# Attention output path: softmax normalisation moved into the probability transpose, with the value product formed directly in transposed layout

A Trainium2 kernel in raw Bass, reviewed for correctness before it was run.

## The reference

~~~python
import jax, jax.numpy as jnp
from jax import lax
import numpy as np
D_MODEL = 1024
BATCH = 1
SEQ = 512
DEPTH = 2
GRID_W = 64
CTX_LEN = 256
HEAD_DIM = 64
A_HEADS = 8
A_KV_HEADS = 2
C_HEADS = 8
C_KV_HEADS = 2
WINDOW = 128
BLOCK = 128
BRANCH_WIDTH = A_HEADS * HEAD_DIM
B_WIDTH = BRANCH_WIDTH
CONV_W = 3
N_BRANCH = 3
N_MOD = 6
ROPE_THETA = 10000.0
PEER_HEADS = 8
N_KEYS = 128
N_EXPERTS = N_KEYS * N_KEYS
PEER_TOPK = 16
PEER_QDIM = 256
PEER_BLOCK = 128
IN_COLS = (A_HEADS + 2 * A_KV_HEADS + C_HEADS + 2 * C_KV_HEADS) * HEAD_DIM + 3 * B_WIDTH + N_BRANCH * D_MODEL
DEEPNORM_ALPHA = (2 * DEPTH) ** 0.25
DEEPNORM_BETA = (8 * DEPTH) ** -0.25
LN_EPS = 1e-6
RMS_EPS = 1e-6
NEG_INF = -1e30
ATTN_SCALE = HEAD_DIM ** -0.5
kernel_name = 'hybrid_dit_gqa_conv_swa_peer'
def _in_splits():
    sizes = (A_HEADS * HEAD_DIM, A_KV_HEADS * HEAD_DIM, A_KV_HEADS * HEAD_DIM,
             C_HEADS * HEAD_DIM, C_KV_HEADS * HEAD_DIM, C_KV_HEADS * HEAD_DIM,
             B_WIDTH, B_WIDTH, B_WIDTH, N_BRANCH * D_MODEL)
    return [int(v) for v in np.cumsum(sizes)[:-1]]
def layer_norm(x, g, b):
    xf = x.astype(jnp.float32)
    mu = jnp.mean(xf, axis=-1, keepdims=True)
    xc = xf - mu
    var = jnp.mean(xc * xc, axis=-1, keepdims=True)
    return (xc * lax.rsqrt(var + LN_EPS) * g + b).astype(x.dtype)
def rms_norm(x, g):
    xf = x.astype(jnp.float32)
    return (xf * lax.rsqrt(jnp.mean(xf * xf, axis=-1, keepdims=True) + RMS_EPS) * g).astype(x.dtype)
def modulate(x, shift, scale):
    return x * (1 + scale) + shift
def axial_rope(n_tok):
    rows = n_tok // GRID_W
    row = jnp.repeat(jnp.arange(rows, dtype=jnp.int32), GRID_W)
    col = jnp.tile(jnp.arange(GRID_W, dtype=jnp.int32), rows)
    quarter = HEAD_DIM // 4
    inv_freq = ROPE_THETA ** (-jnp.arange(quarter, dtype=jnp.float32) / quarter)
    ang = jnp.stack([row, col], axis=-1).astype(jnp.float32)[..., None] * inv_freq
    return jnp.cos(ang), jnp.sin(ang)
def apply_rope(x, cos, sin):
    xr = x.astype(jnp.float32).reshape(*x.shape[:-1], 2, 2, HEAD_DIM // 4)
    x1, x2 = xr[..., 0, :], xr[..., 1, :]
    c = cos[None, :, None]
    s = sin[None, :, None]
    out = jnp.stack([x1 * c - x2 * s, x2 * c + x1 * s], axis=-2)
    return out.reshape(x.shape).astype(x.dtype)
def to_blocks(x):
    b, l = x.shape[:2]
    return jnp.moveaxis(x.reshape(b, l // BLOCK, BLOCK, *x.shape[2:]), 1, 0)
def from_blocks(x):
    nb, b = x.shape[:2]
    return jnp.moveaxis(x, 0, 1).reshape(b, nb * BLOCK, *x.shape[3:])
def dense_gqa(q, k, v, sink_g=None):
    s = jnp.einsum('bqkgd,bskd->bkgqs', q, k).astype(jnp.float32) * ATTN_SCALE
    if sink_g is not None:
        s_sink = jnp.broadcast_to(sink_g.astype(jnp.float32)[None, :, :, None, None], s.shape[:-1] + (1,))
        p = jax.nn.softmax(jnp.concatenate([s, s_sink], axis=-1), axis=-1)[..., :-1]
    else:
        p = jax.nn.softmax(s, axis=-1)
    return jnp.einsum('bkgqs,bskd->bqkgd', p.astype(v.dtype), v)
def banded_attention(q, k, v, k_ctx, v_ctx, sink_g):
    s_len = q.shape[1]
    pad = ((0, 0), (BLOCK, BLOCK), (0, 0), (0, 0))
    def band(t):
        tb = to_blocks(jnp.pad(t, pad))
        return jnp.concatenate([tb[:-2], tb[1:-1], tb[2:]], axis=2)
    valid = jnp.pad(jnp.ones((s_len,), jnp.bool_), (BLOCK, BLOCK)).reshape(-1, BLOCK)
    valid = jnp.concatenate([valid[:-2], valid[1:-1], valid[2:]], axis=1)
    rel = jnp.arange(3 * BLOCK)[None, :] - BLOCK - jnp.arange(BLOCK)[:, None]
    in_win = jnp.abs(rel) <= WINDOW
    n_loc = 3 * BLOCK
    n_ctx = k_ctx.shape[1]
    def blk(args):
        qb, kb, vb, vmask = args
        s_loc = jnp.einsum('bqkgd,bskd->bkgqs', qb, kb).astype(jnp.float32) * ATTN_SCALE
        s_loc = jnp.where(in_win & vmask[None, :], s_loc, NEG_INF)
        s_ctx = jnp.einsum('bqkgd,bskd->bkgqs', qb, k_ctx).astype(jnp.float32) * ATTN_SCALE
        s_sink = jnp.broadcast_to(sink_g.astype(jnp.float32)[None, :, :, None, None], s_ctx.shape[:-1] + (1,))
        p = jax.nn.softmax(jnp.concatenate([s_loc, s_ctx, s_sink], axis=-1), axis=-1).astype(vb.dtype)
        return (jnp.einsum('bkgqs,bskd->bqkgd', p[..., :n_loc], vb)
                + jnp.einsum('bkgqs,bskd->bqkgd', p[..., n_loc:n_loc + n_ctx], v_ctx))
    out = lax.map(blk, (to_blocks(q), band(k), band(v), valid))
    return from_blocks(out)
def short_conv(xb, gb, gc, w):
    z = gc * xb
    half = CONV_W // 2
    zp = jnp.pad(z, ((0, 0), (half, half), (0, 0)))
    n = z.shape[1]
    y = sum(w[i] * zp[:, i:i + n] for i in range(CONV_W))
    return gb * y
def merge_branches(ya, yb, yc, gate_logits, w_branch, w_out):
    gates = jax.nn.sigmoid(gate_logits).reshape(*gate_logits.shape[:-1], N_BRANCH, D_MODEL)
    m = sum(gates[..., i, :] * (y @ w_branch[i]) for i, y in enumerate((ya, yb, yc)))
    return m @ w_out
def token_mixer(h_lat, h_ctx, w_in, q_g, k_g, conv_w, sink, w_branch, w_out, cos, sin, need_ctx):
    bsz, s_len, _ = h_lat.shape
    c_len = h_ctx.shape[1]
    g_a = A_HEADS // A_KV_HEADS
    g_c = C_HEADS // C_KV_HEADS
    splits = _in_splits()
    def heads(t, n):
        return t.reshape(*t.shape[:-1], n, HEAD_DIM)
    qa, ka, va, qc, kc, vc, xb, gb, gc, glog = jnp.split(h_lat @ w_in, splits, axis=-1)
    qa_x, ka_x, va_x, qc_x, kc_x, vc_x, xb_x, gb_x, gc_x, glog_x = jnp.split(h_ctx @ w_in, splits, axis=-1)
    qa = apply_rope(rms_norm(heads(qa, A_HEADS), q_g), cos, sin).reshape(bsz, s_len, A_KV_HEADS, g_a, HEAD_DIM)
    ka = apply_rope(rms_norm(heads(ka, A_KV_HEADS), k_g), cos, sin)
    va = heads(va, A_KV_HEADS)
    ka_x = rms_norm(heads(ka_x, A_KV_HEADS), k_g)
    va_x = heads(va_x, A_KV_HEADS)
    k_all = jnp.concatenate([ka_x, ka], axis=1)
    v_all = jnp.concatenate([va_x, va], axis=1)
    ya = from_blocks(lax.map(lambda qb: dense_gqa(qb, k_all, v_all), to_blocks(qa)))
    ya = ya.reshape(bsz, s_len, A_HEADS * HEAD_DIM)
    sink_g = sink.reshape(C_KV_HEADS, g_c)
    qc = apply_rope(heads(qc, C_HEADS), cos, sin).reshape(bsz, s_len, C_KV_HEADS, g_c, HEAD_DIM)
    kc = apply_rope(heads(kc, C_KV_HEADS), cos, sin)
    vc = heads(vc, C_KV_HEADS)
    kc_x = heads(kc_x, C_KV_HEADS)
    vc_x = heads(vc_x, C_KV_HEADS)
    yc = banded_attention(qc, kc, vc, kc_x, vc_x, sink_g).reshape(bsz, s_len, C_HEADS * HEAD_DIM)
    yb = short_conv(xb, gb, gc, conv_w)
    y_lat = merge_branches(ya, yb, yc, glog, w_branch, w_out)
    if need_ctx:
        qa_x = rms_norm(heads(qa_x, A_HEADS), q_g).reshape(bsz, c_len, A_KV_HEADS, g_a, HEAD_DIM)
        ya_x = dense_gqa(qa_x, ka_x, va_x).reshape(bsz, c_len, A_HEADS * HEAD_DIM)
        qc_x = heads(qc_x, C_HEADS).reshape(bsz, c_len, C_KV_HEADS, g_c, HEAD_DIM)
        yc_x = dense_gqa(qc_x, kc_x, vc_x, sink_g).reshape(bsz, c_len, C_HEADS * HEAD_DIM)
        yb_x = short_conv(xb_x, gb_x, gc_x, conv_w)
        y_ctx = merge_branches(ya_x, yb_x, yc_x, glog_x, w_branch, w_out)
    else:
        y_ctx = None
    return y_lat, y_ctx
def peer(h, w_pq, sub_keys, u_tab, v_tab):
    shape = h.shape
    blocks = h.reshape(-1, PEER_BLOCK, D_MODEL)
    half = PEER_QDIM // 2
    def blk(xb):
        q = (xb @ w_pq).reshape(PEER_BLOCK, PEER_HEADS, 2, half)
        s = jnp.einsum('thpd,hpnd->thpn', q, sub_keys).astype(jnp.float32)
        s1, i1 = lax.top_k(s[:, :, 0], PEER_TOPK)
        s2, i2 = lax.top_k(s[:, :, 1], PEER_TOPK)
        cand = (s1[..., :, None] + s2[..., None, :]).reshape(PEER_BLOCK, PEER_HEADS, PEER_TOPK * PEER_TOPK)
        cand_idx = (i1[..., :, None] * N_KEYS + i2[..., None, :]).reshape(PEER_BLOCK, PEER_HEADS, PEER_TOPK * PEER_TOPK)
        top, pos = lax.top_k(cand, PEER_TOPK)
        expert = jnp.take_along_axis(cand_idx, pos, axis=-1)
        g = jax.nn.softmax(top, axis=-1).astype(xb.dtype)
        u = jnp.take(u_tab, expert, axis=0)
        v = jnp.take(v_tab, expert, axis=0)
        a = jax.nn.gelu(jnp.einsum('td,thkd->thk', xb, u), approximate=False) * g
        return jnp.einsum('thk,thkd->td', a, v)
    return lax.map(blk, blocks).reshape(shape)
def setup_inputs(seed: int = 0) -> dict:
    key = jax.random.key(seed)
    ks = jax.random.split(key, 21)
    L = DEPTH
    D = D_MODEL
    def nrm(k, shape, scale):
        return jax.random.normal(k, shape, jnp.float32) * scale
    return {
        'x': nrm(ks[0], (BATCH, SEQ, D), 1.0),
        'c': nrm(ks[1], (BATCH, D), 1.0),
        'ctx': nrm(ks[2], (BATCH, CTX_LEN, D), 1.0),
        'c_ctx': nrm(ks[3], (D,), 1.0),
        'w_mod': nrm(ks[4], (L, D, N_MOD * D), 0.5 * D ** -0.5),
        'b_mod': nrm(ks[5], (L, N_MOD * D), 0.02),
        'w_in': nrm(ks[6], (L, D, IN_COLS), D ** -0.5),
        'q_norm': 1.0 + nrm(ks[7], (L, HEAD_DIM), 0.02),
        'k_norm': 1.0 + nrm(ks[8], (L, HEAD_DIM), 0.02),
        'conv_w': nrm(ks[9], (L, CONV_W, B_WIDTH), CONV_W ** -0.5),
        'sink': nrm(ks[10], (L, C_HEADS), 0.5),
        'w_branch': nrm(ks[11], (L, N_BRANCH, BRANCH_WIDTH, D), DEEPNORM_BETA * BRANCH_WIDTH ** -0.5),
        'w_out': nrm(ks[12], (L, D, D), DEEPNORM_BETA * D ** -0.5),
        'ln1_g': 1.0 + nrm(ks[13], (L, D), 0.02),
        'ln1_b': nrm(ks[14], (L, D), 0.02),
        'w_pq': nrm(ks[15], (L, D, PEER_HEADS * PEER_QDIM), D ** -0.5),
        'sub_keys': nrm(ks[16], (L, PEER_HEADS, 2, N_KEYS, PEER_QDIM // 2), (PEER_QDIM // 2) ** -0.5),
        'u_tab': nrm(ks[17], (L, N_EXPERTS, D), D ** -0.5),
        'v_tab': nrm(ks[18], (L, N_EXPERTS, D), DEEPNORM_BETA * PEER_HEADS ** -0.5),
        'ln2_g': 1.0 + nrm(ks[19], (L, D), 0.02),
        'ln2_b': nrm(ks[20], (L, D), 0.02),
    }
def reference(x, c, ctx, c_ctx, w_mod, b_mod, w_in, q_norm, k_norm, conv_w, sink, w_branch, w_out,
              ln1_g, ln1_b, w_pq, sub_keys, u_tab, v_tab, ln2_g, ln2_b):
    s_len = x.shape[1]
    cos, sin = axial_rope(s_len)
    alpha = DEEPNORM_ALPHA
    for layer in range(DEPTH):
        need_ctx = layer < DEPTH - 1
        mod = (jax.nn.silu(c) @ w_mod[layer] + b_mod[layer])[:, None, :]
        mod_x = jax.nn.silu(c_ctx) @ w_mod[layer] + b_mod[layer]
        sh1, sc1, g1, sh2, sc2, g2 = jnp.split(mod, N_MOD, axis=-1)
        xsh1, xsc1, xg1, xsh2, xsc2, xg2 = jnp.split(mod_x, N_MOD, axis=-1)
        y, y_x = token_mixer(modulate(x, sh1, sc1), modulate(ctx, xsh1, xsc1), w_in[layer],
                             q_norm[layer], k_norm[layer], conv_w[layer], sink[layer],
                             w_branch[layer], w_out[layer], cos, sin, need_ctx)
        x = layer_norm(alpha * x + g1 * y, ln1_g[layer], ln1_b[layer])
        f = peer(modulate(x, sh2, sc2), w_pq[layer], sub_keys[layer], u_tab[layer], v_tab[layer])
        x = layer_norm(alpha * x + g2 * f, ln2_g[layer], ln2_b[layer])
        if need_ctx:
            ctx = layer_norm(alpha * ctx + xg1 * y_x, ln1_g[layer], ln1_b[layer])
            f_x = peer(modulate(ctx, xsh2, xsc2), w_pq[layer], sub_keys[layer], u_tab[layer], v_tab[layer])
            ctx = layer_norm(alpha * ctx + xg2 * f_x, ln2_g[layer], ln2_b[layer])
    return x
_drawn_inputs = setup_inputs
def setup_inputs(seed=0):
    import zlib
    import numpy as np
    out = dict(_drawn_inputs(seed))
    spreads = {}
    factors = {'ctx': 8.0, 'c_ctx': 7.128, 'b_mod': 7.952, 'q_norm': 8.0, 'k_norm': 8.0, 'sink': 64.0}
    for name, (base, spread) in spreads.items():
        noise = np.random.default_rng([zlib.crc32(name.encode()), seed]).standard_normal(out[name].shape)
        drawn = base * np.exp(spread * noise) if base else spread * noise
        out[name] = __import__('jax').numpy.asarray(drawn.astype(out[name].dtype))
    for name, factor in factors.items():
        out[name] = (out[name] * factor).astype(out[name].dtype)
    return out
~~~

## The kernel before

This version passed the check below.

Parts that the change does not touch are left out, as marked.

~~~python
from contextlib import ExitStack
import concourse.bass as bass
from concourse import mybir
P = 128
D = 1024
KD = D // P
LAYERS = 2
LAT, CTX = 4, 2
TILES = LAT + CTX
TOK = TILES * P
HD = 64
HEADS = 8
KV = 2
BW = HEADS * HD
BC = BW // P
SCALE = HD ** -0.5
ALPHA = (2 * LAYERS) ** 0.25
EPS = 1e-6
NEG = -1e30
LOWEST = -3.4e38
PH = 8
TOPK = 16
NK = 128
EXPERTS = NK * NK
PAIR = 2 * TOPK
UR, VR = 6, 8
NS = 5
LEAD = 3
LAG = 2
BEHIND = 36
ORDER = [(0, 4), (0, 5), (0, 0), (0, 1), (0, 2), (0, 3), (1, 0), (1, 1), (1, 2), (1, 3)]
FIRST = (0, TILES)
COUNT = (TILES, LAT)
KEYS = [(0, (4, 5)), (0, (0, 1)), (0, (2, 3)), (1, (4, 5)), (1, (0, 1)), (1, (2,)), (1, (3,))]
LATE = 6
QUERIES = [(0, 4, False), (0, 0, False), (0, 2, True), (1, 0, False), (1, 2, True)]
CONVS = [(0, 4, 0, 256, 0), (0, 0, 0, 258, 0), (0, 2, 254, 258, 2), (1, 0, 0, 258, 0), (1, 2, 254, 258, 2)]
BRANCHES = (1, 2, 0)
GROUP_CHUNKS = ((0, 1, 2, 3, 4, 5), (0, 1, 2, 3, 4, 5), (0, 1, 2, 3)) * 2 + ((4, 5), (4, 5))
SPLIT = 6
SH1, SC1, G1, SH2, SC2, G2 = range(6)
MODS = 12
TEAMS = ((0,), (1,), (2, 3), (4, 5), (6, 7), (8, 9))
F32 = mybir.dt.float32
U32 = mybir.dt.uint32
ALU = mybir.AluOpType
ACT = mybir.ActivationFunctionType
AX = mybir.AxisListType.X
T_G1, T_L1G, T_L1B, T_G2, T_L2G, T_L2B, NROWS = 0, 2, 3, 4, 6, 7, 8
E_G2, E_L2G, E_L2B = range(3)
ROWS = ((E_G2, T_G2 + 1, 0), (E_L2G, T_L2G, 0), (E_L2B, T_L2B, 0), (E_G2, T_G2, 0),
# ... lines 52 to 54 left out
def team_of(m):
    g = next(g for g, tiles in enumerate(TEAMS) if m in tiles)
    return g, TEAMS[g].index(m)
def keys_job(j):
    tiles = KEYS[j][1]
    return ([[("xt", j, i)] for i in range(len(tiles))] + [[("kvp", j, part)] for part in range(4)] + [[("kvv", j)]]
            + [[("kvr", j, i)] for i in range(len(tiles))] + [[("kvt", j)]])
def queries_job(j):
    return ([[("qx", j)]] + [[("qp", j, 0, part)] for part in range(4)] + [[("qs", j), ("qp", j, 1, 0)]]
            + [[("qr", j, 0, 0), ("qp", j, 1, 1)], [("qr", j, 0, 1), ("qp", j, 1, 2)], [("qp", j, 1, 3)], [("qt", j, 0)]]
            + [[("qr", j, 1, 0)], [("qr", j, 1, 1)], [("qt", j, 1)]])
def conv_job(j):
    return [[("cv", j, st)] for st in range(16)]
def attention(pairs):
    out = [[] for _ in range(5 * len(pairs) + 4)]
    for i, (m, q) in enumerate(pairs):
        for off, kind in enumerate(("sc", "mx", "ex", "tp", "ev", "va", "yn", "ty", "yc")):
            out[5 * i + off].append((kind, m, q))
    return out
def near_part(*tiles, team=None):
    return [loads_of(*tiles, team=team)] + attention([(m, q) for m in tiles for q in range(4)])
def loads_of(*tiles, team=None):
    return [("iw", m) for m in tiles] + ([("in", team)] if team is not None else [])
def far_part(m):
    return attention([(m, q) for q in range(4, 8)])
def attention_alone(m):
    order = ("sc4 sc5 mx4 ex4 mx5 ex5 tp4 ev4 sc6 mx6 va4 yn4 tp5 ev5 ex6 ty4 yc4 sc7 mx7 va5 yn5 tp6 ev6 ex7 ty5 yc5 "
             "va6 yn6 tp7 ev7 ty6 yc6 va7 yn7 ty7 yc7").split()
    return [[(s[:2], m, int(s[2:]))] for s in order]
def merge_first(g):
    out = []
    tiles = TEAMS[g]
    for e in range(6):
        for part in GROUP_CHUNKS[e]:
            out.append([("gp", g, e, part)])
            if e % 3 and part == 1:
                out[-1] += [("ml", m, e - 1) for m in tiles]
            if part == 4:
                out[-1] += [("sg", m, e) for m in tiles]
        if e % 3 == 2:
# ... lines 95 to 192 left out
ENDS = {"kvt": "kv", "on": "out", "turn": "turn", "hn": "hn", "row": "row", "tab": "tab", "sg": "sg", "ml": "ml", "mt": "mt",
        "ev": "ev", "yc": "yc", "mod": "mod", "qt": "q", "cv": "cv"}
LAST = {"on": 6, "mod": 1, "qt": 1, "cv": 15}
# ... lines 196 to 249 left out
def hybrid_dit_peer(nc, x, ctx, cc, w_mod, b_mod, w_qkv, q_norm, k_norm, conv_w, sink, w_conv, w_gb,
                    w_out, ln, w_pq, sub_keys, u_tab, v_tab, rope_c, rope_s, out):
    with ExitStack() as stack:
        def sb(name, shape, dt=F32):
            return stack.enter_context(nc.sbuf_tensor(name, shape, dt))
        def sem(name):
            return stack.enter_context(nc.semaphore(name))
# ... lines 257 to 324 left out
        AK = 36
        arena = sb("arena", [P, AK * 256])
        def region(kb, *shape):
            n = 1
            for v in shape:
# ... lines 330 to 337 left out
            return v
        xTg = region(0, KD, LAT * P)
        rt = region(18, BW)
        rq = region(20, 2, BW)
        rk = region(24, 2, 2 * P)
        stage = region(26, 2, BW)
        xbs = region(18, BW)
        zb = region(20, 260)
        ycv = region(24, 2 * P)
        ybs = region(26, 2 * P)
        xTt = [region(4 * i, KD, P) for i in range(2)]
        ybt = [region(8 + 2 * i, BC, P) for i in range(2)]
        ynear = [region(16, BC, P), region(12, BC, P)]
        sga = [region(18 + 4 * i, D) for i in range(2)]
        mrow = [region(26 + 4 * i, D) for i in range(2)]
        sg = [region(34, BW), region(14, BW)]
        queries = [region(34, BC, P), region(14, BC, P)]
        yfar = region(16, BC, P)
        mT = region(0, KD, P)
        pr = [region(18, 2, TILES * P), region(0, 2, TILES * P), ur[:, 0:2, 0:TILES * P]]
        pts = [region(24, 2, TILES, P), region(6, 2, TILES, P),
               ur[:, 2:4, 0:TILES * P].rearrange("p h (a b) -> p h a b", b=P)]
        ysb = [region(30, 2, P), region(12, 2, P)]
        xTl = region(0, KD, P)
        rtl = region(4, 2 * P)
        rkl = region(5, 2 * P)
        ps = stack.enter_context(nc.psum_tensor("ps", [P, 8 * BW], F32))
        def bank(b, lo=0, hi=BW):
            return ps[:, b * BW + lo:b * BW + hi]
        def near_scores(b, lo, hi):
            return ps[:, b * BW:(b + 4) * BW].rearrange("p (h n) -> p h n", h=2)[:, :, lo:hi]
        def far_scores(b):
            return bank(b + 1).rearrange("p (h n) -> p h n", h=2)
        xts = nc.dram_tensor("xts", [LAYERS, TILES, P, KD, P], F32).ap()
        qts = nc.dram_tensor("qts", [LAYERS, TILES, P, 2 * BW], F32).ap()
        yts = nc.dram_tensor("yts", [LAYERS, TILES, P, BW], F32).ap()
        def row_of(t):
            return t.partition_broadcast(P)
        s = {n: sem(n) for n in (
            "x_in ctx_in x_re hn_mm far_mm small_in ident_made consts_made c_in c_sig c_silu w_used mod_copied mod_tr mod_done "
            "g1_copied cols_done tab_mm tab_done rb_mm row_mm row_done tx_mm xT_done ksq_done ksd_done v_copied rk_done tk_mm kT_done qsq_done "
            "qsd_done rqa_done tqa_mm qTa_done rqc_done tqc_mm qTc_done xbs_done zb_done "
            "yb_done qn_in qf_in t_in y_in s_mm nm_done p_done pt_mm pts_done pv_mm y_done yt_mm yT_done sg_done "
            "m_evac m_done mt_mm mT_done y_read var_m std_m x_mid ht_mm hT_done hn_done keys_in q_copied "
            "qT_mm qT_copied sc_mm sc_copied top_done exp_done idx_done gate_done it_mm it_done dots_done gelu_done "
            "coef_done ct_mm spread_done v_used f_read var_e std_e x_new x_out pool_turn v_chain a_chain").split()}
        w_in = [sem(f"w_in{k}") for k in range(NS)]
        u_in = [sem(f"u_in{k}") for k in range(UR)]
        v_in = [sem(f"v_in{k}") for k in range(VR)]
        for k in range(len(KEYS)):
            s[f"xsp{k}"] = sem(f"xsp{k}")
        for k in range(len(QUERIES)):
            s[f"qsp{k}"] = sem(f"qsp{k}")
        for k in range(len(CONVS)):
            s[f"ysp{k}"] = sem(f"ysp{k}")
        PLAN = plan()
        USED = chunk_counts(PLAN)
        DONE = number_among(PLAN)
        BEFORE = stages_before(PLAN)
        XT_BEFORE = [sum(len(tiles) for _, tiles in KEYS[:j]) for j in range(len(KEYS) + 1)]
        def job_of(l, t):
            return (next(j for j, (ll, tiles) in enumerate(KEYS) if ll == l and t in tiles),
                    next(j for j, (ll, t0, _) in enumerate(QUERIES) if ll == l and t0 <= t < t0 + 2),
                    next(j for j, c in enumerate(CONVS) if c[0] == l and c[1] <= t < c[1] + 2))
        def kept(j):
            return KEYS[j] != (1, (4, 5))
        def columns(j, i):
# ... lines 405 to 407 left out
            return xTg[:, :, c0:c0 + P]
        def pair_of(m, q):
            return (1 if q < 4 else 0), q % 4, (q % 2 if m == SPLIT and q >= 4 else 0)
        def buffers_of(m, q):
            return 0 if q < 4 else 1 + pair_of(m, q)[2]
        def number(m, q):
            return DONE["sc", m, q] - 1
        def two_at_a_time(m, q):
            return m == SPLIT and q > 4
        def place_of(m, e):
# ... lines 418 to 431 left out
        def _(sp):
# ... lines 433 to 447 left out
            def step(d):
# ... lines 449 to 471 left out
                elif kind == "iw":
# ... lines 473 to 478 left out
                    if team_of(m)[1]:
                        turned_left(d)
                    sp.dma_start(queries[team_of(m)[1]].rearrange("p a b -> p (a b)"), qts[l, t, :, BW:2 * BW]).then_inc(s["qn_in"], 16)
                elif kind == "in":
                    c = BEFORE[d]
# ... lines 484 to 487 left out
                    for i, m in enumerate(TEAMS[d[1]]):
                        l, t = ORDER[m]
                        sp.dma_start(xTt[i], xts[l, t]).then_inc(s["t_in"], 16)
                        sp.dma_start(ybt[i].rearrange("p a b -> p (a b)"), yts[l, t]).then_inc(s["y_in"], 16)
                elif kind == "iq":
                    tiles = TEAMS[d[1]]
                    w.wait_ge("m_evac", DONE["ml", tiles[-1], 4])
                    for i, m in enumerate(tiles):
                        l, t = ORDER[m]
                        sp.dma_start(queries[i].rearrange("p a b -> p (a b)"), qts[l, t, :, 0:BW]).then_inc(s["qf_in"], 16)
                elif kind == "gp":
                    load(w_gb[ORDER[TEAMS[d[1]][0]][0], sum(len(c) for c in GROUP_CHUNKS[:d[2]]) + d[3]])
# ... lines 500 to 539 left out
        def _(pool):
            w = Waits(pool, s)
            nc.gpsimd.memset(ident[:], 1.0).then_inc(s["ident_made"], 1)
            pool.wait_ge(s["ident_made"], 1)
            nc.gpsimd.affine_select(out=ident[:], in_=ident[:], compare_op=ALU.is_equal, fill=0.0, base=0,
# ... lines 545 to 587 left out
        def _(pe):
# ... lines 589 to 592 left out
            def chunk():
# ... lines 594 to 596 left out
                return wring[:, c % NS, :]
            def mm(o, lhsT, rhs, first=True, last=True):
                return nc.tensor.matmul(o, lhsT, rhs, start=first, stop=last, skip_group_check=True)
            def turn(o, src):
                return nc.tensor.transpose(o, src, ident[:])
            def free_banks(d):
                c = BEFORE[d]
                w.wait_ge("kT_done", c["kv"])
                w.wait_ge("qTc_done", c["q"])
                w.wait_ge("yb_done", 4 * c["cv"])
                w.wait_ge("x_mid", c["out"])
                w.wait_ge("hT_done", c["turn"])
                w.wait_ge("hn_done", c["hn"])
                w.wait_ge("mod_done", c["mod"])
                w.wait_ge("row_done", c["row"])
                w.wait_ge("tab_done", c["tab"])
                w.wait_ge("pts_done", c["ev"])
                w.wait_ge("yT_done", c["yc"])
                w.wait_ge("sg_done", c["sg"])
                w.wait_ge("m_evac", c["ml"])
                w.wait_ge("mT_done", c["mt"])
            def mod(b, st):
# ... lines 619 to 633 left out
                else:
                    w.wait_ge("mod_copied", b + 1)
                    w.wait_ge("mod_done", b - 1)
                    turn(bank(base + 2 + e % 2, 0, P), msb[:, e % 2, :]).then_inc(s["mod_tr"], 1)
            def make_table(l):
                b = 4 if l else 0
# ... lines 640 to 714 left out
            def conv(j, st):
# ... lines 716 to 726 left out
                else:
                    w.wait_ge("yb_done", e - 1)
                src = chunk().rearrange("p (a b) -> p a b", b=P)
                for k in range(KD):
                    m = mm(bank((4, 5, 6 + c % 2)[u], 0, n), src[:, k, :], xTg[:, k, lo:lo + n], k == 0, k == KD - 1)
                m.then_inc(s["w_used"], 1)
            def scores(m, q):
# ... lines 734 to 738 left out
                if q == 0:
                    free_banks(("sc", m, q))
                    w.wait_ge("qn_in", 16 * (m if m == SPLIT else TEAMS[team_of(m)[0]][-1]) + 16)
                elif q == 4:
                    free_banks(("sc", m, q))
                    w.wait_ge("qf_in", 16 * TEAMS[team_of(m)[0]][-1] + 16)
                if at:
                    w.wait_ge("f_read", FIRST[1])
                    w.wait_ge("spread_done", PH * FIRST[1] // 2)
                    w.wait_ge("sc_copied", PH * FIRST[1])
                    w.wait_ge("qT_copied", PH * FIRST[1])
                w.wait_ge("pts_done", a - (1 if two_at_a_time(m, q) else 0))
                halves = [slice(64 * half, 64 * half + 64) for half in range(2)]
                def close(half):
                    return mm(bank(b + 2 * half, 0, P * len(near)), queries[i][halves[half], c, :],
                              kT[halves[half], br, near[0] * P:(near[-1] + 1) * P])
                def context(half):
                    return mm(bank(b + 1, half * 2 * P, (half + 1) * 2 * P), queries[i][halves[half], c, :],
                              kT[halves[half], br, LAT * P:TOK])
                k = close(0)
                if far:
                    far_count[0] += 1
                    context(1).then_inc(s["far_mm"], 1)
                k = close(1)
                if far:
                    pe.wait_ge(s["far_mm"], far_count[0])
                    k = context(0)
                k.then_inc(s["s_mm"], 1)
            def turn_p(m, q):
                br, _, at = pair_of(m, q)
                near, far = keys_of(m, br)
                p_ = pr[buffers_of(m, q)]
                b0 = 4 - 4 * at
                w.wait_ge("p_done", number(m, q) + 1)
                for half in range(2):
                    for b in range(len(near)):
                        k = turn(bank(b0 + 2 * half, b * P, (b + 1) * P), p_[:, half, b * P:(b + 1) * P])
                    for b in range(len(far)):
                        o = (len(near) + b) * P
                        k = turn(bank(b0 + 1, (2 * half + b) * P, (2 * half + b + 1) * P), p_[:, half, o:o + P])
                k.then_inc(s["pt_mm"], 1)
            def values(m, q):
                a = number(m, q)
                br, _, at = pair_of(m, q)
                near, far = keys_of(m, br)
                tiles = near + far
                w.wait_ge("pts_done", a + 1)
                w.wait_ge("yT_done", a - (1 if two_at_a_time(m, q) else 0))
                for half in range(2):
                    for b, kt in enumerate(tiles):
                        k = mm(bank(7 - 4 * at, half * HD, (half + 1) * HD), pts[buffers_of(m, q)][:, half, b, :],
                               vals[:, br, kt, half * HD:(half + 1) * HD], b == 0, b == len(tiles) - 1)
                k.then_inc(s["pv_mm"], 1)
            def turn_y(m, q):
                a = number(m, q)
                w.wait_ge("y_done", a + 1)
                turn(bank(7 - 4 * pair_of(m, q)[2], P, 2 * P), ysb[0 if q < 4 else 1][:, a % 2, :]).then_inc(s["yt_mm"], 1)
            def merge(g, e, part):
                tiles = TEAMS[g]
                branch = BRANCHES[e % 3]
                if (e, part) == (0, 0):
                    free_banks(("gp", g, e, part))
                    w.wait_ge("t_in", 16 * (tiles[-1] + 1))
                elif (e, part) == (3, 0):
                    free_banks(("gp", g, e, part))
                elif (e, part) == (0, 4):
                    w.wait_ge("y_in", 16 * (tiles[-1] + 1))
                src = chunk().rearrange("p (a b) -> p a b", b=BW)
                for i, m in enumerate(tiles):
                    b = 4 + 2 * place_of(m, e)
                    if part == 0:
                        before = e - 1 if place_of(m, e - 1) == place_of(m, e) else e - 2
                        if before >= 0:
                            w.wait_ge("sg_done", DONE["sg", m, before])
                    elif part == 4 and group_before(m, e) is not None:
                        w.wait_ge("m_evac", DONE["ml", m, group_before(m, e)])
                    for a in range(2):
# ... lines 816 to 822 left out
            def merge_far(m, hf, part):
                if part == 0:
                    w.wait_ge("pts_done", DONE["ev", m, 7])
                    w.wait_ge("yT_done", DONE["yc", m, 7])
                src = chunk().rearrange("p (a b) -> p a b", b=BW)
                for a in range(2):
# ... lines 829 to 885 left out
            def four_sums(row):
# ... lines 887 to 889 left out
                if row % P == 0:
                    w.wait_ge("f_read", n)
                    w.wait_ge("tab_done", 1)
                    if n == SPLIT:
                        w.wait_ge("pts_done", DONE["ev", SPLIT, 7])
                for r in range(row, row + 4):
                    pe.wait_ge(v_in[r % VR], 16 * (r // VR + 1))
# ... lines 897 to 932 left out
            for at, steps in PLAN:
                if at:
                    peer(*at)
                for d in steps:
# ... lines 937 to 951 left out
                    elif kind == "qp":
                        queries_product(*job)
                    elif kind == "qt":
                        turn_queries(*job)
                    elif kind == "cv":
                        conv(*job)
                    elif kind == "sc":
                        scores(*job)
                    elif kind == "tp":
                        turn_p(*job)
                    elif kind == "va":
                        values(*job)
                    elif kind == "ty":
                        turn_y(*job)
                    elif kind == "gp":
                        merge(*job)
                    elif kind == "ga":
                        merge_far(*job)
                    elif kind == "mt":
                        turn_m(*job)
                    elif kind == "wo":
                        project_out(*job)
                    elif kind == "turn":
                        turn_h(*job)
                    elif kind == "hn":
                        turn_back(*job)
# ... lines 978 to 987 left out
        def _(act):
# ... lines 989 to 1000 left out
            def make_table(l):
                b = 4 if l else 0
                w.wait_ge("tab_mm", l + 1)
                if l:
                    w.wait_ge("rb_mm", 2 * FIRST[1])
                    w.wait_ge("row_mm", 4)
                nc.scalar.copy(table[:], ps[0:NROWS, b * BW:(b + 2) * BW]).then_inc(s["tab_done"], 1)
            def row(r):
                place, _, l = ROWS[r]
# ... lines 1010 to 1012 left out
                w.wait_ge("row_mm", r + 1)
                nc.scalar.copy(rows[:, place, :], ps[:, b * BW:(b + 2) * BW]).then_inc(s["row_done"], 1)
            def modulate(o, b, l, kind, shift, scale):
                for k in range(KD):
# ... lines 1017 to 1049 left out
            def queries_out(j, br):
# ... lines 1051 to 1060 left out
                name = "qTc_done" if br else "qTa_done"
                nc.scalar.copy(flat(stage), ps[:, (4 + 2 * br) * BW:(6 + 2 * br) * BW]).then_inc(s[name], 1)
                act.wait_ge(s[name], j + 1)
                nc.scalar.dma_start(qts[l, t0:t0 + 2, :, br * BW:(br + 1) * BW].rearrange("t p n -> p t n"), stage
                                    ).then_inc(s[f"qsp{j}"], 16)
            def conv(j, st):
# ... lines 1067 to 1069 left out
                if u == 0:
                    w.wait_ge("w_used", USED["cv", j, st])
                    w.wait_ge("zb_done", e)
                    nc.scalar.copy(xbs[:, 0:n], bank(4, 0, n)).then_inc(s["xbs_done"], 1)
                elif u == 3:
                    w.wait_ge("yb_done", e + 1)
                    nc.scalar.dma_start(yts[l, t0:t0 + 2, :, c * P:(c + 1) * P].rearrange("t p n -> p t n"),
                                        ybs[:, 0:2 * P].rearrange("p (t n) -> p t n", n=P)).then_inc(s[f"ysp{j}"], 16)
            def exponentials(m, q):
                a = number(m, q)
                l = ORDER[m][0]
                br, c, at = pair_of(m, q)
                near, far = keys_of(m, br)
                b = 4 - 4 * at
                n = len(near) * P
                w.wait_ge("nm_done", a + 1)
                w.wait_ge("pt_mm", a - (1 if two_at_a_time(m, q) else 0))
                w.wait_ge("y_done", a - 1)
                if q == 0:
                    for k in range(BEFORE["ex", m, q]["q"]):
                        w.wait_ge(f"qsp{k}", 32)
                    for k in range(BEFORE["ex", m, q]["cv"]):
                        w.wait_ge(f"ysp{k}", 64)
                if (m, q) == (SPLIT, 4):
                    w.wait_ge(f"xsp{LATE}", 16)
                p_ = pr[buffers_of(m, q)]
                parts = 2 if far else 1
                for hd in range(2):
                    bias = nm[:, a % 2, hd:hd + 1]
                    if br:
                        nc.scalar.activation(sums[:, a % 2, parts, hd:hd + 1], sinks[:, l, 2 * c + hd:2 * c + hd + 1],
                                             ACT.Exp, bias=bias)
                    k = nc.scalar.activation(p_[:, hd, 0:n], bank(b + 2 * hd, 0, n), ACT.Exp, bias=bias, scale=SCALE,
                                             accum_out=sums[:, a % 2, 0, hd:hd + 1])
                    if far:
                        k = nc.scalar.activation(p_[:, hd, n:n + 2 * P], bank(b + 1, hd * 2 * P, (hd + 1) * 2 * P), ACT.Exp,
                                                 bias=bias, scale=SCALE, accum_out=sums[:, a % 2, 1, hd:hd + 1])
                k.then_inc(s["p_done"], 1)
            def turned_p(m, q):
                a = number(m, q)
                br, _, at = pair_of(m, q)
                near, far = keys_of(m, br)
                n = len(near)
                w.wait_ge("pt_mm", a + 1)
                w.wait_ge("pv_mm", a - (1 if two_at_a_time(m, q) else 0))
                b = 4 - 4 * at
                k = nc.scalar.copy(pts[buffers_of(m, q)][:, :, 0:n, :].rearrange("p h a b -> p h (a b)"), near_scores(b, 0, n * P))
                if far:
                    k = nc.scalar.copy(pts[buffers_of(m, q)][:, :, n:n + CTX, :].rearrange("p h a b -> p h (a b)"), far_scores(b))
                k.then_inc(s["pts_done"], 1)
            def turned_y(m, q):
                br, c, at = pair_of(m, q)
                w.wait_ge("yt_mm", number(m, q) + 1)
                o = ynear[team_of(m)[1]] if br else yfar
                nc.scalar.copy(o[:, c, :], bank(7 - 4 * at, P, 2 * P)).then_inc(s["yT_done"], 1)
            def gate(m, e):
                g, i = team_of(m)
                at = place_of(m, e)
                w.wait_ge("w_used", USED["gp", g, e, 3])
                if e % 3 == 2:
                    o = sga[i][:, e // 3 * BW:(e // 3 + 1) * BW]
                else:
                    o = sg[at]
                    if group_before(m, e) is not None:
                        w.wait_ge("m_evac", DONE["ml", m, group_before(m, e)])
                nc.scalar.activation(o, bank(4 + 2 * at), ACT.Sigmoid).then_inc(s["sg_done"], 1)
            def turned_m(m, hf):
                w.wait_ge("mt_mm", 2 * m + hf + 1)
                nc.scalar.copy(flat(mT[:, 4 * hf:4 * hf + 4, :]), bank(4 + hf)).then_inc(s["mT_done"], 1)
            def gate_row(m):
                w.wait_ge("rb_mm", 2 * m + 1)
                w.wait_ge("mt_mm", 2 * m + 2)
                nc.scalar.copy(mrow[team_of(m)[1]], ps[:, 4 * BW:6 * BW]).then_inc(s["g1_copied"], 1)
            def out_root(m):
                w.wait_ge("var_m", m + 1)
# ... lines 1145 to 1152 left out
            def copy_q(j):
                w.wait_ge("w_used", USED["q", j, 1])
                w.wait_ge("qT_mm", j)
                nc.scalar.copy(flat(q_sb), bank(2, 0, 2 * P)).then_inc(s["q_copied"], 1)
            def copy_qT(j):
                w.wait_ge("qT_mm", j + 1)
                w.wait_ge("sc_mm", j)
                nc.scalar.copy(flat(qT_sb), bank(2, 2 * P, 4 * P)).then_inc(s["qT_copied"], 1)
            def copy_scores(j):
                w.wait_ge("sc_mm", j + 1)
                w.wait_ge("top_done", j - 1)
                nc.scalar.copy(flat(sc[j % 2]), bank(3, 0, 2 * P)).then_inc(s["sc_copied"], 1)
            def exp_top(j):
                w.wait_ge("top_done", j + 1)
# ... lines 1167 to 1240 left out
        def _(dve):
# ... lines 1242 to 1249 left out
            dve.wait_ge(s["c_in"], 32)
            def over(a, n):
                return a.rearrange("p (h o) -> p h o", o=1).to_broadcast([P, a.shape[1], n])
            def of_all(a, n):
# ... lines 1254 to 1288 left out
            def key_squares(j):
# ... lines 1290 to 1300 left out
                ch.wait()
                v.tensor_scalar(kss[:, 0:n, :], kss[:, 0:n, :], 1.0 / HD, EPS, ALU.mult, ALU.add).then_inc(s["ksq_done"], 1)
            def keys_ready(j, i):
                l, tiles = KEYS[j]
# ... lines 1305 to 1319 left out
            def query_squares(j):
# ... lines 1321 to 1330 left out
                ch.wait()
                v.tensor_scalar(qss[:], qss[:], 1.0 / HD, EPS, ALU.mult, ALU.add).then_inc(s["qsq_done"], 1)
            def queries_ready(j, br, i):
                l, t0, _ = QUERIES[j]
# ... lines 1335 to 1350 left out
            def conv(j, st):
# ... lines 1352 to 1362 left out
                elif u == 2:
                    w.wait_ge("zb_done", e + 1)
                    w.wait_ge("yb_done", e)
                    for i in range(3):
                        tap = convw[:, l, c, i:i + 1]
# ... lines 1368 to 1373 left out
                elif u == 3:
# ... lines 1375 to 1377 left out
                    else:
                        for k in range(BEFORE["cv", j, st]["q"]):
                            w.wait_ge(f"qsp{k}", 32)
                        if j:
                            w.wait_ge(f"ysp{j - 1}", 64)
                    v.tensor_tensor(ybs, ycv, bank(6 + c % 2, left, left + 2 * P), ALU.mult).then_inc(s["yb_done"], 1)
            def maxima(m, q):
                a = number(m, q)
# ... lines 1386 to 1389 left out
                n = len(near) * P
                w.wait_ge("s_mm", a + 1)
                if br and far:
                    for side, kt, lo in ((0, t - 1, 0), (1, t + 1, n - P)):
                        if kt in near:
                            edge = near_scores(b, lo, lo + P)
                            ch.inc(v.tensor_tensor(edge, edge, tri[:, side:side + 1, :].to_broadcast([P, 2, P]), ALU.add))
                top2 = mx[:, a % 2, 0, :]
                if far:
                    ch.inc(v.tensor_reduce(mx[:, a % 2, 1, :], far_scores(b), AX, ALU.max))
                ch.wait()
                ch.inc(v.tensor_reduce(top2, near_scores(b, 0, n), AX, ALU.max))
                ch.wait()
                if far:
                    ch.inc(v.tensor_tensor(top2, top2, mx[:, a % 2, 1, :], ALU.max))
                    ch.wait()
                w.wait_ge("p_done", a - 1)
                if br:
                    x_ = v.scalar_tensor_tensor(out=nm[:, a % 2, :], in0=top2, scalar=-SCALE,
                                                in1=nsink[:, l, 2 * c:2 * c + 2], op0=ALU.mult, op1=ALU.min)
                else:
                    x_ = v.tensor_scalar(nm[:, a % 2, :], top2, -SCALE, None, ALU.mult)
                x_.then_inc(s["nm_done"], 1)
            def attended(m, q):
                a = number(m, q)
                br, _, at = pair_of(m, q)
                w.wait_ge("p_done", a + 1)
                parts = 1 + (ORDER[m][1] < LAT) + br
                if parts > 1:
                    ch.inc(v.tensor_reduce(total[:, a % 2, :], sums[:, a % 2, 0:parts, :].rearrange("p k h -> p h k"), AX, ALU.add))
                    ch.wait()
                ch.inc(v.reciprocal(rec[:, a % 2, :], total[:, a % 2, :] if parts > 1 else sums[:, a % 2, 0, :]))
                ch.wait()
                w.wait_ge("pv_mm", a + 1)
                w.wait_ge("yt_mm", a - 1)
                v.tensor_tensor(ysb[0 if q < 4 else 1][:, a % 2, :].rearrange("p (h f) -> p h f", f=HD),
                                bank(7 - 4 * at, 0, P).rearrange("p (h f) -> p h f", f=HD), over(rec[:, a % 2, :], HD),
                                ALU.mult).then_inc(s["y_done"], 1)
            def make_table(l):
                w.wait_ge("mod_done", MODS * (l + 1))
                w.wait_ge("tab_mm", l)
                for r, what in ((T_G1, G1), (T_G2, G2)):
                    ch.inc(v.tensor_copy(cols[:, :, r:r + 2], mod_t[:, l, KD * what:KD * (what + 1), :]))
                ch.inc(v.tensor_copy(cols[:, :, T_L1G:T_L1B + 1], ln_t[:, 4 * l:4 * l + 2, :].rearrange("p w k -> p k w")))
                v.tensor_copy(cols[:, :, T_L2G:T_L2B + 1], ln_t[:, 4 * l + 2:4 * l + 4, :].rearrange("p w k -> p k w")
                              ).then_inc(s["cols_done"], 1)
            def merged(m, e):
                g, i = team_of(m)
                at = place_of(m, e)
                o = mrow[i][:, e // 3 * BW:(e // 3 + 1) * BW]
                w.wait_ge("sg_done", DONE["sg", m, e])
                w.wait_ge("w_used", USED["gp", g, e, 5])
                ch.wait()
# ... lines 1443 to 1449 left out
            def merged_far(m, hf):
                i = team_of(m)[1]
                o = mrow[i][:, hf * BW:(hf + 1) * BW]
                kept_gates = sga[i][:, hf * BW:(hf + 1) * BW]
                w.wait_ge("sg_done", DONE["sg", m, 5])
                w.wait_ge("w_used", USED["ga", m, hf, 1])
                ch.wait()
# ... lines 1457 to 1519 left out
            def route_step(j, k):
# ... lines 1521 to 1588 left out
                elif k == 15:
                    ch.wait()
                    v.tensor_scalar(idx[:, at:at + TOPK], idxf[:, j // 2 % 2, j % 2 * TOPK:(j % 2 + 1) * TOPK],
                                    float(l * EXPERTS), None, ALU.add).then_inc(s["idx_done"], 1)
                    w.wait_ge("exp_done", j + 1)
                    ch.inc(v.reciprocal(tsum[:, 1:2], tsum[:, 0:1]))
                    ch.wait()
                    v.tensor_scalar(gates[:, at:at + TOPK], te[:], tsum[:, 1:2], None, ALU.mult).then_inc(s["gate_done"], 1)
            def turn_picks(pair):
                w.wait_ge("it_mm", pair + 1)
# ... lines 1599 to 1664 left out
            dve.wait_ge(s["small_in"], 160)
            ch.inc(v.tensor_scalar(nsink[:], sinks[:], -1.0, None, ALU.mult))
            ch.wait()
            for at, steps in PLAN:
                if at:
                    peer(*at)
                for d in steps:
# ... lines 1672 to 1674 left out
                    elif kind == "kvv":
                        key_squares(*job)
                    elif kind == "kvr":
                        keys_ready(*job)
                    elif kind == "qs":
                        query_squares(*job)
                    elif kind == "qr":
                        queries_ready(*job)
                    elif kind == "cv":
                        conv(*job)
                    elif kind == "mx":
                        maxima(*job)
                    elif kind == "yn":
                        attended(*job)
                    elif kind == "tab":
                        make_table(*job)
                    elif kind == "ml":
                        merged(*job)
                    elif kind == "mk":
                        merged_far(*job)
                    elif kind == "on":
                        out_norm(*job)
                    elif kind == "lead":
                        lead(*job)
def _rope_tables():
    import numpy as np
    quarter = HD // 4
    row = np.repeat(np.arange(LAT * P // 64), 64)
    col = np.tile(np.arange(64), LAT * P // 64)
    inv = np.power(np.float32(10000.0), -np.arange(quarter, dtype=np.float32) / np.float32(quarter)).astype(np.float32)
    ang = (np.stack([row, col], -1).astype(np.float32)[..., None] * inv).astype(np.float32)
    c, s = np.cos(ang), np.sin(ang)
    cos = np.stack([c, c], 2)
    sin = np.stack([-s, s], 2)
    place = lambda a: np.ascontiguousarray(a.reshape(LAT, P, HD).transpose(1, 0, 2))
    return place(cos), place(sin)
def kernel(x, c, ctx, c_ctx, w_mod, b_mod, w_in, q_norm, k_norm, conv_w, sink, w_branch, w_out, ln1_g, ln1_b,
# ... lines 1712 to 1716 left out
    L = LAYERS
# ... lines 1718 to 1746 left out
    for n, v in a.items():
        arrays[f"in_{n}"] = np.ascontiguousarray(v)
        aps[n] = nc.dram_tensor(f"in_{n}", v.shape, mybir.dt.from_np(v.dtype), kind="ExternalInput").ap()
    out = nc.dram_tensor("out_0", (1, LAT * P, D), F32, kind="ExternalOutput").ap()
# ... lines 1751 to 1754 left out
~~~

## The change

The attention stage used to transpose the unnormalised probabilities, multiply by the values, scale each row by the reciprocal sum, and transpose the result back through PSUM. The new version builds `diag(1/sum)` per head on VectorE and uses it as the moving operand of the probability transpose, so P^T comes out already normalised. The value product then takes the values as stationary operand and P^T as moving operand, and writes Y^T directly into the two partition halves of one bank. The final transpose, its VectorE scaling step and two semaphores go away, and the per-pair pipeline gets shorter.

~~~diff
--- before.py
+++ after.py
@@ -65,11 +65,11 @@
             + [[("qr", j, 1, 0)], [("qr", j, 1, 1)], [("qt", j, 1)]])
 def conv_job(j):
     return [[("cv", j, st)] for st in range(16)]
 def attention(pairs):
-    out = [[] for _ in range(5 * len(pairs) + 4)]
+    out = [[] for _ in range(5 * len(pairs) + 2)]
     for i, (m, q) in enumerate(pairs):
-        for off, kind in enumerate(("sc", "mx", "ex", "tp", "ev", "va", "yn", "ty", "yc")):
+        for off, kind in ((0, "sc"), (1, "mx"), (2, "ex"), (3, "dg"), (4, "tp"), (4, "ev"), (5, "va"), (6, "yc")):
             out[5 * i + off].append((kind, m, q))
     return out
 def near_part(*tiles, team=None):
     return [loads_of(*tiles, team=team)] + attention([(m, q) for m in tiles for q in range(4)])
@@ -77,10 +77,10 @@
     return [("iw", m) for m in tiles] + ([("in", team)] if team is not None else [])
 def far_part(m):
     return attention([(m, q) for q in range(4, 8)])
 def attention_alone(m):
-    order = ("sc4 sc5 mx4 ex4 mx5 ex5 tp4 ev4 sc6 mx6 va4 yn4 tp5 ev5 ex6 ty4 yc4 sc7 mx7 va5 yn5 tp6 ev6 ex7 ty5 yc5 "
-             "va6 yn6 tp7 ev7 ty6 yc6 va7 yn7 ty7 yc7").split()
+    order = ("sc4 sc5 mx4 ex4 mx5 dg4 ex5 tp4 ev4 dg5 sc6 va4 yc4 tp5 ev5 mx6 ex6 sc7 va5 yc5 dg6 mx7 ex7 tp6 ev6 dg7 "
+             "va6 yc6 tp7 ev7 va7 yc7").split()
     return [[(s[:2], m, int(s[2:]))] for s in order]
 def merge_first(g):
     out = []
     tiles = TEAMS[g]
@@ -356,9 +356,9 @@
         mT = region(0, KD, P)
         pr = [region(18, 2, TILES * P), region(0, 2, TILES * P), ur[:, 0:2, 0:TILES * P]]
         pts = [region(24, 2, TILES, P), region(6, 2, TILES, P),
                ur[:, 2:4, 0:TILES * P].rearrange("p h (a b) -> p h a b", b=P)]
-        ysb = [region(30, 2, P), region(12, 2, P)]
+        scaled = [region(30, 2, P), region(12, 2, P), ur[:, 4, 0:2 * P].rearrange("p (h n) -> p h n", n=P)]
         xTl = region(0, KD, P)
         rtl = region(4, 2 * P)
         rkl = region(5, 2 * P)
         ps = stack.enter_context(nc.psum_tensor("ps", [P, 8 * BW], F32))
@@ -376,9 +376,9 @@
         s = {n: sem(n) for n in (
             "x_in ctx_in x_re hn_mm far_mm small_in ident_made consts_made c_in c_sig c_silu w_used mod_copied mod_tr mod_done "
             "g1_copied cols_done tab_mm tab_done rb_mm row_mm row_done tx_mm xT_done ksq_done ksd_done v_copied rk_done tk_mm kT_done qsq_done "
             "qsd_done rqa_done tqa_mm qTa_done rqc_done tqc_mm qTc_done xbs_done zb_done "
-            "yb_done qn_in qf_in t_in y_in s_mm nm_done p_done pt_mm pts_done pv_mm y_done yt_mm yT_done sg_done "
+            "yb_done qn_in qf_in t_in y_in s_mm nm_done p_done scale_done pt_mm pts_done pv_mm yT_done sg_done "
             "m_evac m_done mt_mm mT_done y_read var_m std_m x_mid ht_mm hT_done hn_done keys_in q_copied "
             "qT_mm qT_copied sc_mm sc_copied top_done exp_done idx_done gate_done it_mm it_done dots_done gelu_done "
             "coef_done ct_mm spread_done v_used f_read var_e std_e x_new x_out pool_turn v_chain a_chain").split()}
         w_in = [sem(f"w_in{k}") for k in range(NS)]
@@ -767,33 +767,30 @@
             def turn_p(m, q):
                 br, _, at = pair_of(m, q)
                 near, far = keys_of(m, br)
                 p_ = pr[buffers_of(m, q)]
+                by_rows = scaled[buffers_of(m, q)]
                 b0 = 4 - 4 * at
-                w.wait_ge("p_done", number(m, q) + 1)
+                w.wait_ge("scale_done", number(m, q) + 1)
                 for half in range(2):
                     for b in range(len(near)):
-                        k = turn(bank(b0 + 2 * half, b * P, (b + 1) * P), p_[:, half, b * P:(b + 1) * P])
+                        k = mm(bank(b0 + 2 * half, b * P, (b + 1) * P), p_[:, half, b * P:(b + 1) * P], by_rows[:, half, :])
                     for b in range(len(far)):
                         o = (len(near) + b) * P
-                        k = turn(bank(b0 + 1, (2 * half + b) * P, (2 * half + b + 1) * P), p_[:, half, o:o + P])
+                        k = mm(bank(b0 + 1, (2 * half + b) * P, (2 * half + b + 1) * P), p_[:, half, o:o + P], by_rows[:, half, :])
                 k.then_inc(s["pt_mm"], 1)
             def values(m, q):
                 a = number(m, q)
                 br, _, at = pair_of(m, q)
                 near, far = keys_of(m, br)
                 tiles = near + far
                 w.wait_ge("pts_done", a + 1)
                 w.wait_ge("yT_done", a - (1 if two_at_a_time(m, q) else 0))
-                for half in range(2):
-                    for b, kt in enumerate(tiles):
-                        k = mm(bank(7 - 4 * at, half * HD, (half + 1) * HD), pts[buffers_of(m, q)][:, half, b, :],
-                               vals[:, br, kt, half * HD:(half + 1) * HD], b == 0, b == len(tiles) - 1)
+                for b, kt in enumerate(tiles):
+                    for half in range(2):
+                        k = mm(bank(7 - 4 * at, 0, P)[half * HD:(half + 1) * HD, :], vals[:, br, kt, half * HD:(half + 1) * HD],
+                               pts[buffers_of(m, q)][:, half, b, :], b == 0, b == len(tiles) - 1)
                 k.then_inc(s["pv_mm"], 1)
-            def turn_y(m, q):
-                a = number(m, q)
-                w.wait_ge("y_done", a + 1)
-                turn(bank(7 - 4 * pair_of(m, q)[2], P, 2 * P), ysb[0 if q < 4 else 1][:, a % 2, :]).then_inc(s["yt_mm"], 1)
             def merge(g, e, part):
                 tiles = TEAMS[g]
                 branch = BRANCHES[e % 3]
                 if (e, part) == (0, 0):
@@ -960,10 +957,8 @@
                     elif kind == "tp":
                         turn_p(*job)
                     elif kind == "va":
                         values(*job)
-                    elif kind == "ty":
-                        turn_y(*job)
                     elif kind == "gp":
                         merge(*job)
                     elif kind == "ga":
                         merge_far(*job)
@@ -1083,9 +1078,9 @@
                 b = 4 - 4 * at
                 n = len(near) * P
                 w.wait_ge("nm_done", a + 1)
                 w.wait_ge("pt_mm", a - (1 if two_at_a_time(m, q) else 0))
-                w.wait_ge("y_done", a - 1)
+                w.wait_ge("scale_done", a - 1)
                 if q == 0:
                     for k in range(BEFORE["ex", m, q]["q"]):
                         w.wait_ge(f"qsp{k}", 32)
                     for k in range(BEFORE["ex", m, q]["cv"]):
@@ -1118,11 +1113,11 @@
                     k = nc.scalar.copy(pts[buffers_of(m, q)][:, :, n:n + CTX, :].rearrange("p h a b -> p h (a b)"), far_scores(b))
                 k.then_inc(s["pts_done"], 1)
             def turned_y(m, q):
                 br, c, at = pair_of(m, q)
-                w.wait_ge("yt_mm", number(m, q) + 1)
+                w.wait_ge("pv_mm", number(m, q) + 1)
                 o = ynear[team_of(m)[1]] if br else yfar
-                nc.scalar.copy(o[:, c, :], bank(7 - 4 * at, P, 2 * P)).then_inc(s["yT_done"], 1)
+                nc.scalar.copy(o[:, c, :], bank(7 - 4 * at, 0, P)).then_inc(s["yT_done"], 1)
             def gate(m, e):
                 g, i = team_of(m)
                 at = place_of(m, e)
                 w.wait_ge("w_used", USED["gp", g, e, 3])
@@ -1409,23 +1404,22 @@
                                                 in1=nsink[:, l, 2 * c:2 * c + 2], op0=ALU.mult, op1=ALU.min)
                 else:
                     x_ = v.tensor_scalar(nm[:, a % 2, :], top2, -SCALE, None, ALU.mult)
                 x_.then_inc(s["nm_done"], 1)
-            def attended(m, q):
+            def scales(m, q):
                 a = number(m, q)
-                br, _, at = pair_of(m, q)
+                br, _, _ = pair_of(m, q)
                 w.wait_ge("p_done", a + 1)
                 parts = 1 + (ORDER[m][1] < LAT) + br
                 if parts > 1:
                     ch.inc(v.tensor_reduce(total[:, a % 2, :], sums[:, a % 2, 0:parts, :].rearrange("p k h -> p h k"), AX, ALU.add))
                     ch.wait()
                 ch.inc(v.reciprocal(rec[:, a % 2, :], total[:, a % 2, :] if parts > 1 else sums[:, a % 2, 0, :]))
                 ch.wait()
-                w.wait_ge("pv_mm", a + 1)
-                w.wait_ge("yt_mm", a - 1)
-                v.tensor_tensor(ysb[0 if q < 4 else 1][:, a % 2, :].rearrange("p (h f) -> p h f", f=HD),
-                                bank(7 - 4 * at, 0, P).rearrange("p (h f) -> p h f", f=HD), over(rec[:, a % 2, :], HD),
-                                ALU.mult).then_inc(s["y_done"], 1)
+                w.wait_ge("pt_mm", a - (1 if two_at_a_time(m, q) else 0))
+                o = scaled[buffers_of(m, q)]
+                ch.inc(v.tensor_scalar(o[:, 0, :], ident[:], rec[:, a % 2, 0:1], None, ALU.mult))
+                v.tensor_scalar(o[:, 1, :], ident[:], rec[:, a % 2, 1:2], None, ALU.mult).then_inc(s["scale_done"], 1)
             def make_table(l):
                 w.wait_ge("mod_done", MODS * (l + 1))
                 w.wait_ge("tab_mm", l)
                 for r, what in ((T_G1, G1), (T_G2, G2)):
@@ -1683,10 +1677,10 @@
                     elif kind == "cv":
                         conv(*job)
                     elif kind == "mx":
                         maxima(*job)
-                    elif kind == "yn":
-                        attended(*job)
+                    elif kind == "dg":
+                        scales(*job)
                     elif kind == "tab":
                         make_table(*job)
                     elif kind == "ml":
                         merged(*job)
~~~

## The check

The check is the build for the chip, then a run in the instruction-level simulator with its race detector on. The run must end, and the outputs must be finite and agree with the reference within bounds. The ways it can end:

A. it passes
B. a data race: two accesses to the same memory (SBUF, PSUM or DRAM) that nothing orders, a PSUM bank conflict among them
C. a semaphore race: a wait that different increments can meet, or an increment or clear that is not ordered with a wait and can change what the wait sees
D. deadlock or hang: instructions wait on each other for ever, whether the build finds the cycle, the simulator stops, or the run times out
E. NaN or inf turns up in an output or on the way
F. wrong values: finite, but they differ from the reference by more than the check allows
G. a read of memory that was never written or still holds another tile's data, or an access out of bounds
H. the build refuses the kernel: no space, an operand or instruction that the hardware rules do not allow, or a check of the builder such as low-precision accumulation
I. the chip stops the program with an error

## The review, before the run

**Algebra and layout.** `turn_p` computes `p_.T @ diag(rec)`, so entry [key, query] is p[query, key]·rec[query].
- `values` contracts over keys with `vals` [128, 64] as stationary operand. It writes 64 × 128 at partitions `half * HD`.
- The old path transposed columns `half*64+f` into the same rows, so `turned_y` copies the same picture from `bank(7 - 4 * at, 0, P)`. All 128 partitions of it are written.
- Off-diagonal terms are 0 times a finite value. Each sum holds a term near 1, so `rec` is finite.

**Accumulation in one bank (least trusted place).** The two halves are now interleaved accumulation groups in one bank, each with its own start flag.
- They cover partitions 0–63 and 64–127, which are separate quadrants. The Trainium skill's PSUM page says a start clears bits only in the written quadrants of the bank, so half 1's start leaves half 0's sum alone.
- Different row tiles of one tiling mode may not write one bank and quadrant at the same time, which is why `scores` keeps `far_mm`. Here both matmuls use all 128 rows and differ in column tile, which the same page permits on disjoint partitions.
- `pv_mm` sits only on the last matmul. `scores` already relies on in-order completion across tiles in the same way.
- The operand rules are the remaining risk: fp32, 128 × 64, output at partition 64.

**`scaled` buffers.** VectorE writes, PE reads.
- The write waits for `pt_mm >= a`, so the previous pair's transpose is done. For SPLIT q > 4 it waits for `a-1`, and the buffers alternate 1, 2, 1, 2, so the last user is pair a-2.
- PE waits `scale_done >= a+1`. VectorE passed `p_done >= a+1` first, so PE is also ordered behind ACT's writes to `pr` and its PSUM reads.
- `scale_done` is on the second of two in-order VectorE writes, the same pattern as `cols_done`.
- `region(30)` and `region(12)` have the same place and size as the old `ysb`. The overlap with `ynear[1]` is closed by `m_evac` → `iq` → `qf_in` → `s_mm`. `mrow[1]` is written later, behind `w_used`.
- The new `ur[:, 4, 0:2*P]` is inside UR = 6. Tile 5's gathers and dots must be finished before SPLIT's far scores, which need the late keys. Tile 6's gathers need its own routing, after this attention. Slots 0–3 already rely on that order.

**`ident` read by VectorE.** By then VectorE has waited on PE work that itself used `ident`.

**Other reuse.**
- `sums[a%2]`: `scale_done >= a-1` replaces `y_done >= a-1`, and the reader a-2 is covered.
- `rec` is read after `ch.wait()`.
- `pts` still uses `pv_mm`. Bank 7/3 uses `yT_done`; VectorE no longer reads it.

**Deadlock, regular pipeline.** Steps are sc, mx, ex, dg, tp+ev, va+next sc, yc+next mx. The last index is 5(n-1)+6 = 5n+1, which fits length 5n+2. Every wait points to an earlier plan entry.

**Deadlock, `attention_alone`**, with A = number of q4:
- PE: sc4 sc5 tp4 sc6 va4 tp5 sc7 va5 tp6 va6 tp7 va7.
- ACT: ex4 ex5 ev4 yc4 ev5 ex6 yc5 ex7 ev6 yc6 ev7 yc7.
- VectorE: mx4 mx5 dg4 dg5 mx6 dg6 mx7 dg7.
- sc6 needs `pts_done` A+1 (ev4) and sc7 needs A+2 (ev5).
- ex6 needs `pt_mm` A+1 (tp4); ex7 needs `pt_mm` and `scale_done` A+2 (tp5, dg5).
- dg7 needs `pt_mm` A+2 (tp5).
- va6 needs `yT_done` A+1 (yc4), and va7 needs A+2 (yc5).
- yc4 needs va4, behind sc6 and ev4, both already satisfied. There is no cycle.

**Semaphores.** Only VectorE increments `scale_done`. No visible user of `y_done` or `yt_mm` remains.

**Numerics.** Rounding moves by about one fp32 step; only near-ties in top-k could notice.

Chances: A 80, B 5, C 1, D 3, E 1, F 4, G 2, H 4, I 0.

Forecast: A.

## The result

The version passed the check. It also gave the right result on a Trainium2 chip.

## Why

No run with a part left out is shown. The pass and the right result on the chip are the evidence; the reasons below come from the code, and the slips are not run.

**Two open accumulation groups in one bank.** `values` now loops `for b, kt in enumerate(tiles):` outside `for half in range(2):`. Half 1 therefore issues its `b == 0` start while half 0's sum is still open.
- The output is `bank(7 - 4 * at, 0, P)[half * HD:(half + 1) * HD, :]`, so the halves occupy partitions 0–63 and 64–127, two quadrants each.
- The Trainium skill's PSUM page says a start clears bits over the bank only in the quadrants written, and that groups in different quadrants are independent.
- The slip: with the new loop order but the old placement (same partitions, columns `half * HD`), half 1's start would clear half 0's bits. Half 0's second tile would then overwrite its first, giving finite, wrong values.
- The two column tiles need no semaphore between them, unlike the row tiles in `scores`, which keep `far_mm`.

**The diagonal buffers.** The old code used `ysb[0 if q < 4 else 1][:, a % 2, :]`. A pair now fills both halves, so that alternation is gone.
- For ordinary pairs `exponentials` waits `pt_mm` at a before it raises `p_done`, and `scales` waits `p_done` at a+1. The previous transpose has finished reading. The direct `pt_mm` wait in `scales` has the same count, so it repeats that order.
- For SPLIT with q above 4 both waits drop to a-1. This is safe because `scaled[buffers_of(m, q)]` gives q = 4, 5, 6, 7 the buffers 1, 2, 1, 2.
- The slip: keeping the old index would put q = 5 on q = 4's buffer. `dg5` comes after `tp4` in plan order but on another engine, and it would wait only for pairs before q = 4. It could overwrite the diagonal while `tp4` reads it.

**The third buffer in `ur`.** Slot 4 is inside `UR` = 6. The odd pairs that use it pass `w.wait_ge("f_read", FIRST[1])` in `scores`, a count of 6; its increment is left out, but by its use in `four_sums` it should mean that expert work for tiles 0–5 is done. Tile 6's gathers need indices computed from tile 6's own attention result.

**Arena overlaps.** `scaled[0]` is at 30–31 KB, inside `mrow[1]`, and `scaled[1]` is at 12–13 KB, inside `ynear[1]`. `ysb` stood there too, but `scaled` is written earlier in the pair.
- The new write still follows `p_done`, and so the first scores.
- At q = 0 those follow `free_banks` with `x_mid`. At q = 4 they follow `qf_in`, which is loaded only after `m_evac` of the last near merge.

**Replaced semaphores.** `scale_done` rises once per pair, on VectorE only.
- `turn_p` waits a+1, which includes `p_done` because `scales` waited for it first.
- `exponentials` waits a-1, which frees `sums[:, a % 2]` from pair a-2.
- `turned_y` now waits `pv_mm`, and `values` waits `yT_done`, so bank 7 or 3 is handed back and forth.

**Order.** In `attention_alone`, `ex7` needs `tp5` and `dg5`; `dg7` needs `ex7` and `tp5`; `va7` needs `ev7` and `yc5`. Each needed step stands earlier in the list. In `attention` the last index is 5(n-1)+6 = 5n+1, which fits the 5n+2 lists.

**Numbers.** Each softmax sum holds a term near one, so the reciprocal is finite, and zeros off the diagonal multiply finite values.

The left-out lines hold the full plan, the Pool gathers, the increments of `f_read` and `x_mid`, and whatever makes PE and VectorE wait for `ident`. Their ordering rests on the pass, not on text that can be quoted.

## On a chip

A simulator pass leaves open whether silicon keeps the two open groups apart in one bank and lets two column tiles write it together. The skill's PSUM page gives both as allowed on trn2, the first as measured and the second as quoted from AWS, and the chip run here was right.

## The review in hindsight

The forecast was right. The deciding step was placing the two interleaved groups in separate quadrants: "half 1's start leaves half 0's sum alone". The second was working out the SPLIT buffers as "1, 2, 1, 2" against the wait at a-1, since the old two-way index would not have held there. The engine-by-engine listing of `attention_alone` matches the printed order and shows no cycle among those steps.

Two arguments were thinner than the code allows. For `ur[:, 4, 0:2*P]` the review argued that the far scores "need the late keys". The printed `w.wait_ge("f_read", FIRST[1])` under `if at:` in `scores` is the direct guard and was not quoted.

For `region(30)` the review leaned on "the same place and size as the old `ysb`". The new write begins earlier in the pair, after `p_done` instead of after `pv_mm`, so the start of the lifetime needed its own check. For `region(12)` it did give that chain; for `region(30)` the `x_mid` wait in `free_banks` was the line to name.

## What to carry to other kernels

When a loop swap leaves two accumulation groups open in one bank, check that their outputs lie in different 32-partition quadrants; disjoint columns with a start on each group are not enough. When a buffer takes over another's place, compare both ends of its lifetime, and match every relaxed wait count with the number of buffers that really alternate. When a semaphore is replaced, list what the old one ordered by transitivity and find the new chain for each item.
